# Mixture-of-experts item loop: expert weight chunks reordered into paired blocks, with hidden-block transposes done in pairs over two PSUM banks

A Trainium2 kernel in raw Bass, reviewed for correctness before it was run.

## The reference

~~~python
import jax, jax.numpy as jnp
from jax import lax
import numpy as np
D_MODEL = 1024
BATCH = 1
SEQ = 256
DEPTH = 2
D_PLE = 256
HEAD_DIM = 64
FOX_WIDTH = D_MODEL // 2
FOX_HEADS = FOX_WIDTH // HEAD_DIM
HGRN_WIDTH = D_MODEL // 2
HGRN_HEADS = HGRN_WIDTH // HEAD_DIM
HGRN_KEY_DIM = HEAD_DIM
HGRN_VAL_DIM = HEAD_DIM
D_MIX = FOX_WIDTH + HGRN_WIDTH
IN_SPLIT_SIZES = (FOX_WIDTH, FOX_WIDTH, FOX_WIDTH, FOX_HEADS, HGRN_WIDTH, HGRN_WIDTH, HGRN_WIDTH, HGRN_WIDTH)
D_IN = sum(IN_SPLIT_SIZES)
IN_SPLIT_IDX = tuple(int(v) for v in np.cumsum(IN_SPLIT_SIZES)[:-1])
Q_BLOCK = 128
CHUNK = 64
D_FF = 2816
N_EXPERTS = 8
TOP_K = 2
D_EXPERT = 3584
N_DENSE = (DEPTH + 1) // 2
N_MOE = DEPTH // 2
EPS = 1e-6
kernel_name = "hybrid_fox_hgrn2_moe_ple_trunk"
def rmsnorm(x, gain):
    xf = x.astype(jnp.float32)
    y = xf * lax.rsqrt(jnp.mean(xf * xf, axis=-1, keepdims=True) + EPS)
    return (y * gain.astype(jnp.float32)).astype(x.dtype)
def head_rmsnorm(x, gain, n_heads):
    b, s, w = x.shape
    xh = x.reshape(b, s, n_heads, w // n_heads)
    return rmsnorm(xh, gain.reshape(n_heads, w // n_heads)).reshape(b, s, w)
def forgetting_attention(q, k, v, fgate_logit, fgate_bias):
    b, s, _ = q.shape
    h, dh = FOX_HEADS, HEAD_DIM
    q = q.reshape(b, s, h, dh)
    k = k.reshape(b, s, h, dh)
    v = v.reshape(b, s, h, dh)
    log_f = jax.nn.log_sigmoid(fgate_logit.astype(jnp.float32) + fgate_bias.astype(jnp.float32))
    c = jnp.cumsum(log_f, axis=1).transpose(0, 2, 1)
    nb = s // Q_BLOCK
    q_blocks = q.reshape(b, nb, Q_BLOCK, h, dh).transpose(1, 0, 3, 2, 4)
    c_blocks = c.reshape(b, h, nb, Q_BLOCK).transpose(2, 0, 1, 3)
    starts = jnp.arange(nb, dtype=jnp.int32) * Q_BLOCK
    k_pos = jnp.arange(s, dtype=jnp.int32)
    scale = dh ** -0.5
    def attend_block(args):
        q_blk, c_blk, start = args
        logits = jnp.einsum('bhqd,bkhd->bhqk', q_blk, k, preferred_element_type=jnp.float32) * scale
        logits = logits + c_blk[..., None] - c[:, :, None, :]
        q_pos = start + jnp.arange(Q_BLOCK, dtype=jnp.int32)
        causal = k_pos[None, :] <= q_pos[:, None]
        probs = jax.nn.softmax(jnp.where(causal, logits, -jnp.inf), axis=-1)
        return jnp.einsum('bhqk,bkhd->bqhd', probs.astype(v.dtype), v)
    out = lax.map(attend_block, (q_blocks, c_blocks, starts))
    return out.transpose(1, 0, 2, 3, 4).reshape(b, s, h * dh)
def hgrn2_recurrence(q, f_logit, i_in, lower_bound):
    b, s, _ = q.shape
    h, dk, dv = HGRN_HEADS, HGRN_KEY_DIM, HGRN_VAL_DIM
    f32 = jnp.float32
    lb = lower_bound.astype(f32).reshape(h, dk)
    log_f = jnp.logaddexp(jnp.log(lb), jnp.log1p(-lb) + jax.nn.log_sigmoid(f_logit.astype(f32).reshape(b, s, h, dk)))
    key = -jnp.expm1(log_f)
    nc = s // CHUNK
    def to_chunks(a, d):
        return a.reshape(b, nc, CHUNK, h, d).transpose(1, 0, 3, 2, 4)
    q_c = to_chunks(q.astype(f32), dk)
    k_c = to_chunks(key, dk)
    v_c = to_chunks(i_in.astype(f32), dv)
    b_c = jnp.cumsum(to_chunks(log_f, dk), axis=3)
    causal = jnp.tril(jnp.ones((CHUNK, CHUNK), dtype=bool))[:, :, None]
    def chunk_step(state, inp):
        q_t, k_t, v_t, b_t = inp
        decay = jnp.exp(jnp.where(causal, b_t[:, :, :, None, :] - b_t[:, :, None, :, :], -jnp.inf))
        scores = jnp.einsum('bhtd,bhsd,bhtsd->bhts', q_t, k_t, decay)
        out = jnp.einsum('bhts,bhsv->bhtv', scores, v_t) + jnp.einsum('bhtd,bhdv->bhtv', q_t * jnp.exp(b_t), state)
        b_end = b_t[:, :, -1:, :]
        new_state = jnp.exp(b_end[:, :, 0, :])[..., None] * state + jnp.einsum('bhsd,bhsv->bhdv', k_t * jnp.exp(b_end - b_t), v_t)
        return new_state, out
    state0 = jnp.zeros((b, h, dk, dv), f32)
    _, o = lax.scan(chunk_step, state0, (q_c, k_c, v_c, b_c))
    return o.transpose(1, 0, 3, 2, 4).reshape(b, s, h * dv).astype(q.dtype)
def swiglu(u, w_gate, w_up, w_down):
    return (jax.nn.silu(u @ w_gate) * (u @ w_up)) @ w_down
def moe_swiglu(u, w_router, w_gate, w_up, w_down):
    b, s, d = u.shape
    t = u.reshape(b * s, d)
    logits = jnp.dot(t, w_router, preferred_element_type=jnp.float32)
    top_logit, top_idx = lax.top_k(logits, TOP_K)
    top_w = jax.nn.softmax(top_logit, axis=-1)
    gate = jnp.einsum('tk,tke->te', top_w, jax.nn.one_hot(top_idx, N_EXPERTS, dtype=jnp.float32)).astype(u.dtype)
    out = jnp.zeros_like(t)
    for e in range(N_EXPERTS):
        out = out + gate[:, e:e + 1] * swiglu(t, w_gate[e], w_up[e], w_down[e])
    return out.reshape(b, s, d)
def setup_inputs(seed: int = 0) -> dict:
    key = jax.random.key(seed)
    ks = jax.random.split(key, 21)
    def nrm(k, shape, scale):
        return jax.random.normal(k, shape, jnp.float32) * scale
    def gain(k, shape):
        return 1.0 + nrm(k, shape, 0.02)
    return {
        'x': nrm(ks[0], (BATCH, SEQ, D_MODEL), 1.0),
        'p': nrm(ks[1], (DEPTH, BATCH, SEQ, D_PLE), 1.0),
        'w_in': nrm(ks[2], (DEPTH, D_MODEL, D_IN), D_MODEL ** -0.5),
        'fox_gate_bias': 2.0 + nrm(ks[3], (DEPTH, FOX_HEADS), 0.5),
        'fox_out_gain': gain(ks[4], (DEPTH, FOX_WIDTH)),
        'hgrn_lb_logits': nrm(ks[5], (DEPTH, HGRN_WIDTH), 0.1),
        'hgrn_out_gain': gain(ks[6], (DEPTH, HGRN_WIDTH)),
        'w_out': nrm(ks[7], (DEPTH, D_MIX, D_MODEL), D_MIX ** -0.5),
        'mix_norm_gain': gain(ks[8], (DEPTH, D_MODEL)),
        'ffn_norm_gain': gain(ks[9], (DEPTH, D_MODEL)),
        'ple_norm_gain': gain(ks[10], (DEPTH, D_MODEL)),
        'w_ffn_gate': nrm(ks[11], (N_DENSE, D_MODEL, D_FF), D_MODEL ** -0.5),
        'w_ffn_up': nrm(ks[12], (N_DENSE, D_MODEL, D_FF), D_MODEL ** -0.5),
        'w_ffn_down': nrm(ks[13], (N_DENSE, D_FF, D_MODEL), D_FF ** -0.5),
        'w_router': nrm(ks[14], (N_MOE, D_MODEL, N_EXPERTS), D_MODEL ** -0.5),
        'w_exp_gate': nrm(ks[15], (N_MOE, N_EXPERTS, D_MODEL, D_EXPERT), D_MODEL ** -0.5),
        'w_exp_up': nrm(ks[16], (N_MOE, N_EXPERTS, D_MODEL, D_EXPERT), D_MODEL ** -0.5),
        'w_exp_down': nrm(ks[17], (N_MOE, N_EXPERTS, D_EXPERT, D_MODEL), D_EXPERT ** -0.5),
        'w_ple': nrm(ks[18], (DEPTH, D_PLE, D_MODEL), D_PLE ** -0.5),
        'w_ple_gate': nrm(ks[19], (DEPTH, D_MODEL, D_MODEL), D_MODEL ** -0.5),
        'final_norm_gain': gain(ks[20], (D_MODEL,)),
    }
def reference(x, p, w_in, fox_gate_bias, fox_out_gain, hgrn_lb_logits, hgrn_out_gain, w_out, mix_norm_gain, ffn_norm_gain, ple_norm_gain, w_ffn_gate, w_ffn_up, w_ffn_down, w_router, w_exp_gate, w_exp_up, w_exp_down, w_ple, w_ple_gate, final_norm_gain):
    lb_cum = jnp.cumsum(jax.nn.softmax(hgrn_lb_logits.astype(jnp.float32), axis=0), axis=0)
    lower_bounds = lb_cum - lb_cum[0:1]
    h = x
    for i in range(DEPTH):
        u = rmsnorm(h, mix_norm_gain[i])
        z = u @ w_in[i]
        fq, fk, fv, fg, hq, hf, hi, hg = jnp.split(z, IN_SPLIT_IDX, axis=-1)
        a_out = head_rmsnorm(forgetting_attention(fq, fk, fv, fg, fox_gate_bias[i]), fox_out_gain[i], FOX_HEADS)
        r_out = head_rmsnorm(hgrn2_recurrence(hq, hf, hi, lower_bounds[i]), hgrn_out_gain[i], HGRN_HEADS) * jax.nn.silu(hg)
        h = h + jnp.concatenate([a_out, r_out], axis=-1) @ w_out[i]
        u = rmsnorm(h, ffn_norm_gain[i])
        j = i // 2
        if i % 2 == 0:
            h = h + swiglu(u, w_ffn_gate[j], w_ffn_up[j], w_ffn_down[j])
        else:
            h = h + moe_swiglu(u, w_router[j], w_exp_gate[j], w_exp_up[j], w_exp_down[j])
        u = rmsnorm(h, ple_norm_gain[i])
        h = h + (p[i] @ w_ple[i]) * jax.nn.sigmoid(u @ w_ple_gate[i])
    return rmsnorm(h, final_norm_gain)
_drawn_inputs = setup_inputs
def setup_inputs(seed=0):
    import zlib
    import numpy as np
    out = dict(_drawn_inputs(seed))
    spreads = {}
    factors = {'hgrn_out_gain': 4.846,
     'ple_norm_gain': 40.115,
     'final_norm_gain': 25.621,
     'ffn_norm_gain': 2.877,
     'fox_out_gain': 2.723}
    for name, (base, spread) in spreads.items():
        noise = np.random.default_rng([zlib.crc32(name.encode()), seed]).standard_normal(out[name].shape)
        drawn = base * np.exp(spread * noise) if base else spread * noise
        out[name] = __import__('jax').numpy.asarray(drawn.astype(out[name].dtype))
    for name, factor in factors.items():
        out[name] = (out[name] * factor).astype(out[name].dtype)
    return out
~~~

## The kernel before

This version passed the check below.

Parts that the change does not touch are left out, as marked.

~~~python
from contextlib import ExitStack
import concourse.bass as bass
from concourse import mybir
P = 128
DEPTH = 2
SEQ = 256
TT = SEQ // P
D = 1024
KT = D // P
DPLE = 256
PKT = DPLE // P
HD = 64
NH = 8
W = NH * HD
NP = NH // 2
DIN = 7 * W + NH
DFF = 2816
NE = 8
DEX = 3584
NC = 512
HALF = KT // 2
CHUNK = HALF * NC
RAW = 7
SPLIT = 6
LEAD = 4
FFR = (DFF + NC - 1) // NC
EXR = DEX // NC
CAP = 96
MORE = (SEQ - 1) // CAP
OVER = (2 * SEQ) // (CAP + 1)
FIELDS = 7
ITEMS = NE + OVER
EPS = 1e-6
NEG = -1.0e30
LEVELS = [1, 2, 4, 8, 16, 32, 64]
NL = len(LEVELS) + 1
STEPS = len(LEVELS) + 3
ALU = mybir.AluOpType
ACT = mybir.ActivationFunctionType
F32 = mybir.dt.float32
F32R = mybir.dt.float32r
I32 = mybir.dt.int32
U32 = mybir.dt.uint32
AX = mybir.AxisListType.X
COL = dict(fq=0, fk=W, fv=2 * W, fg=3 * W, hq=3 * W + NH, hf=4 * W + NH, hi=5 * W + NH, hg=6 * W + NH)
IN_ORDER = ["hg", "hf", "hq", "fq", "fk", "hi", "fv"]
OUT_ORDER = [(1, 1), (0, 1), (0, 0), (1, 0)]
IN_TRANSPOSED = ["hf", "fq", "fk", "hq"]
ROW_NORM = lambda k: (k % 3) * DEPTH * KT + (k // 3) * KT
GAINS = DEPTH * KT
ROW_FOX = 3 * DEPTH * KT
ROW_HGRN = ROW_FOX + DEPTH * NP
ROW_LB = ROW_HGRN + DEPTH * NP
EXP_ORDER = [("g", 0, 0), ("g", 0, 1), ("u", 0, 0), ("u", 0, 1)]
for _r in range(1, EXR):
    EXP_ORDER += [(_k, _c, _h) for _k, _c in ((("g", _r), ("d", _r - 1), ("u", _r)) if _r < EXR - 1 else
                                              (("g", _r), ("u", _r), ("d", _r - 1))) for _h in range(2)]
EXP_ORDER += [("d", EXR - 1, 0), ("d", EXR - 1, 1)]
EXP_LOADS = len(EXP_ORDER)
assert EXP_LOADS % RAW == 0 and EXP_LOADS % SPLIT == 0
def ff_halves(r):
    return 2 if DFF - r * NC >= NC else 1
def static_chunks():
    order = []
    for l in range(DEPTH):
        order += [("in", l, c, hf) for c in IN_ORDER for hf in range(2)]
        order += [("out", l, n, hf) for n, hf in OUT_ORDER]
        if l == 0:
            for r in range(FFR - 1):
                order += [("fg", l, r, hf) for hf in range(2)]
                if r >= 1:
                    order += [("fd", l, r - 1, hf) for hf in range(2)]
                order += [("fu", l, r, hf) for hf in range(2)]
            order += [("fg", l, FFR - 1, 0), ("fu", l, FFR - 1, 0)]
            order += [("fd", l, FFR - 2, hf) for hf in range(2)] + [("fd", l, FFR - 1, 0)]
            order += ple_chunks(l)
    return order
def ple_chunks(l):
    return [("pe", l, 0, 0)] + [("pg", l, n, hf) for n in range(2) for hf in range(2)]
assert ff_halves(FFR - 1) == 1 and all(ff_halves(r) == 2 for r in range(FFR - 1))
QUARTERS = [(0, 0), (0, 1), (1, 0), (1, 1)]
STATIC = static_chunks()
NSTATIC = len(STATIC)
TAIL = ple_chunks(1)
TURN_NORM = [0, 2, 3, 4, 6, 7]
TURN_MIX = [1, 5]
MOE_NORM = 4
def split_before(turn):
    return 4 * turn - (4 if turn > TURN_NORM[MOE_NORM] else 0)
def step_bank(s):
    return 6 if s % 2 == 1 else 4
# ... lines 92 to 97 left out
def trunk(nc, x, p, w_in, fox_gate_bias, fox_out_gain, hgrn_lb_logits, hgrn_out_gain, w_out,
# ... lines 99 to 101 left out
    with ctx:
        def sb(name, shape, dt=F32):
            return ctx.enter_context(nc.sbuf_tensor(name, shape, dt))
        def sem(name):
            return ctx.enter_context(nc.semaphore(name))
# ... lines 107 to 123 left out
        rows = sb("rows", [P, P])
        ident = sb("ident", [P, P])
        masks = sb("masks", [P, NL, P])
        causal = sb("causal", [P, P])
# ... lines 128 to 201 left out
        psum = [ctx.enter_context(nc.psum_tensor(f"bank{i}", [P, NC], F32)) for i in range(8)]
# ... lines 203 to 207 left out
        tok = nc.dram_tensor("tok", [SEQ, D], F32).ap()
        ybuf = nc.dram_tensor("ybuf", [2 * SEQ + P, D], F32).ap()
# ... lines 210 to 261 left out
        NN = 3 * DEPTH + 1
# ... lines 263 to 384 left out
        def _(pool):
            nc.gpsimd.memset(rows[:, :], 0.0).then_inc(rows_zeroed, 1)
            nc.gpsimd.memset(eps[:, :], EPS).then_inc(eps_ready, 1)
            nc.gpsimd.memset(ident[:, :], 0.0).then_inc(ident_zeroed, 1)
            pool.wait_ge(ident_zeroed, 1)
            nc.gpsimd.affine_select(out=ident[:, :], in_=ident[:, :], compare_op=ALU.not_equal, fill=1.0,
# ... lines 391 to 431 left out
            def fetch(i, turns):
                pool.wait_ge(pool_turn, turns)
                pool.wait_ge(get_ready, i + 1)
                nc.gpsimd.tensor_tensor(idle, spare, spare, ALU.add).then_inc(pool_turn, 1)
                nc.gpsimd.indirect_dma_start(xg[0:CAP, :], None, tok, bass.IndirectOffsetOnAxis(ap=get_row[0:CAP, :], axis=0)).then_inc(xg_in, 16)
# ... lines 437 to 460 left out
        def _(act):
# ... lines 462 to 479 left out
            def hi_upto(m):
                while ahead[0] <= min(m, NSTATIC - 1):
                    n = ahead[0]
                    act.wait_ge(filled[n % RAW], 16 * fills(n))
                    if n >= SPLIT:
                        act.wait_ge(consumed, n - SPLIT + 1)
                    nc.scalar.activation(whi[:, n % SPLIT, :], raw[:, n % RAW, :], ACT.Copy).then_inc(hi_a, 1)
                    ahead[0] += 1
            def hi(n, i):
                s = NSTATIC + n
                act.wait_ge(*exp_filled(n, i))
                act.wait_ge(consumed, i * EXP_LOADS + (s - SPLIT + 1))
                nc.scalar.activation(whi[:, s % SPLIT, :], raw[:, s % RAW, :], ACT.Copy).then_inc(hi_a, 1)
            def hi_parts(turn, t):
                for q in range(2):
                    act.wait_ge(tmp_ready, 4 * turn + 2 * t + q + 1)
                    s = slice(t * P, (t + 1) * P)
                    nc.scalar.activation(uTh[:, 4 * q:4 * q + 4, s], uT[:, 4 * q:4 * q + 4, s], ACT.Copy).then_inc(uh_ready, 1)
            def unit_exp(l, u):
                act.wait_ge(nmax_ready[l], u + 1)
# ... lines 500 to 507 left out
            def pT_out(l, u):
                act.wait_ge(pT_psum[l], u + 1)
                nc.scalar.activation(probsT[u], bank(SBANK[u], 4, P), ACT.Copy).then_inc(pT_ready[l], 1)
            def head_square(l, j, b, ready, count):
                act.wait_ge(ready, count)
# ... lines 513 to 519 left out
            def head_hi(l, j):
                half, t = 1 - j // 2, j % 2
                act.wait_ge(tmp_ready, 4 * TURN_MIX[l] + j + 1)
                s = (slice(None), slice(4 * half, 4 * half + 4), slice(t * P, (t + 1) * P))
                nc.scalar.activation(uTh[s], uT[s], ACT.Copy).then_inc(uh_ready, 1)
            def mixer(l):
                first = STATIC.index(("in", l, "hg", 0))
# ... lines 527 to 550 left out
                if l == 0:
                    act.wait_ge(consts, CONSTS)
                    nc.scalar.activation(pickr[:, :, :], pick[:, :, :], ACT.Copy)
                act.wait_ge(negc_ready[l], 1)
                nc.scalar.activation(negr[:, 0, :], negc[:, :], ACT.Copy).then_inc(negh_ready, 1)
                for j, (to, scale) in enumerate(((hqT, 1.0), (qT, HD ** -0.5), (kT, 1.0))):
                    for c in range(2):
                        u = 5 + 2 * j + c
                        out_of(to[:, 2 * c:2 * c + 2, :], bank(u % 4, 2, SEQ), ACT.Copy, scale, consumed, first + u)
                        hi_upto(first + u + (4 if j == 0 and c == 0 else 5))
                for par in range(2):
                    act.wait_ge(lev[l], 2 * (STEPS - 1) + par + 1)
                    nc.scalar.activation(cross[:, par::2, :], bank(step_bank(STEPS - 1) + par, NP, P), ACT.Copy).then_inc(cross_ready[l], 1)
                hi_upto(first + 16)
                out_of(hv[:, 0, :], bank(3), ACT.Copy, 1.0, tile0_in[l], 2)
                unit_exp(l, 0)
                unit_exp(l, 1)
                out_of(hv[:, 1, :], bank(0), ACT.Copy, 1.0, consumed, first + 12)
                hi_upto(first + 17)
                pT_out(l, 0)
# ... lines 571 to 575 left out
                head_square(l, 1, HGRN_BANK[1], hgrn_o[l], 2)
                out_of(fv[:, 0, :], bank(1), ACT.Copy, 1.0, tile0_in[l], 3)
                pT_out(l, 2)
                pT_out(l, 3)
# ... lines 580 to 582 left out
                head_hi(l, 0)
                out_of(fv[:, 1, :], bank(2), ACT.Copy, 1.0, consumed, first + 14)
                pT_out(l, 4)
                pT_out(l, 5)
# ... lines 587 to 590 left out
                head_root(l, 2)
                if l == 0:
                    hi_upto(first + 18)
                else:
                    hi(0, 0)
                head_square(l, 3, FOX_BANK[1], fox_o[l], 2)
                head_root(l, 3)
                head_hi(l, 2)
                if l == 0:
                    hi_upto(first + 19)
                else:
                    hi(1, 0)
                head_hi(l, 3)
            def p_hi(l):
                act.wait_ge(pT_ps[l], 1)
                nc.scalar.activation(pT[0][:, :, :], bank(P_BANK[l], PKT, SEQ), ACT.Copy).then_inc(pT_hi[l], 1)
            def gate(l, t, n, *ready):
                act.wait_ge(*ready)
                nc.scalar.activation(sig[:, t, n * NC:(n + 1) * NC], bank(4 + 2 * t + n), ACT.Sigmoid).then_inc(ple_sig[l], 1)
            def turn_hi(i, r):
                act.wait_ge(exT_ps, i * EXR + (r + 1))
                nc.scalar.activation(exhT[r % 2][0][:, :, 0:CAP], bank(4, 4, CAP), ACT.Copy).then_inc(exT_hi, 1)
            act.wait_ge(eps_ready, 1)
            for t in range(TT):
                act.wait_ge(x_in[t], 16)
                norm(0, t)
            for t in range(TT):
                hi_upto(t)
                hi_parts(TURN_NORM[0], t)
            hi_upto(2)
            mixer(0)
            out0 = STATIC.index(("out", 0, *OUT_ORDER[0]))
            nc.scalar.preload_act_table(ACT.Sqrt)
            hi_upto(out0 + 5)
            act.wait_ge(h_ready[1], 2)
            norm(1, 0)
            hi_upto(out0 + 6)
            hi_parts(TURN_NORM[1], 0)
            hi_upto(out0 + 7)
            act.wait_ge(h_ready[1], 4)
            norm(1, 1)
            nc.scalar.preload_act_table(ACT.Silu)
            hi_upto(out0 + 8)
# ... lines 634 to 645 left out
            def hidden_hi(r):
                nt = 2 * ff_halves(r)
                hi_upto(done(("fg", 0, r + 1, 0) if r + 1 < FFR else ("fu", 0, r, ff_halves(r) - 1)) + 1)
                for t in range(TT):
                    act.wait_ge(ffT_ps, 2 * r + t + 1)
                    nc.scalar.activation(ffT[0][:, t, 0:nt, :], bank(2 + t, 4, P)[:, 0:nt, :], ACT.Copy).then_inc(ffT_hi, 1)
            silu(0)
            for r in range(1, FFR):
# ... lines 654 to 657 left out
            for t in range(TT):
                act.wait_ge(ffT_ps, 2 * (FFR - 1) + t + 1)
                nc.scalar.activation(lastT[0][:, t, :, :], bank(2 + t, 4, P)[:, 0:2, :], ACT.Copy).then_inc(ffT_hi, 1)
            nc.scalar.preload_act_table(ACT.Sqrt)
            hi_upto(pe0 + 1)
# ... lines 663 to 688 left out
            def tokens_hi(i, q):
                act.wait_ge(xT_ps, i * 2 + (q + 1))
                nc.scalar.activation(uTeh[:, 4 * q:4 * q + 4, 0:CAP], bank(TOKENS[q], 4, CAP), ACT.Copy).then_inc(euh_ready, 1)
            def last_hi(t):
                for q in range(2):
                    act.wait_ge(uT_psum, 4 * TURN_NORM[5] + 2 * t + q + 1)
                    s = slice(t * P, (t + 1) * P)
                    nc.scalar.activation(uTh[:, 4 * q:4 * q + 4, s], bank(4 + 2 * t + q, 4, P), ACT.Copy).then_inc(uh_ready, 1)
            def y_out(i):
                act.wait_ge(consumed, i * EXP_LOADS + (NSTATIC + EXP_LOADS))
                act.wait_ge(scattered, i * 16 + 16)
                for q in range(2):
                    nc.scalar.activation(ysb[0:CAP, q * NC:(q + 1) * NC], bank(5 + q)[0:CAP, :], ACT.Copy).then_inc(y_ready, 1)
            def hi_rows(t):
                nc.scalar.activation(half_rows[0][t], un[:, t, :].rearrange("p (k n) -> p k n", k=KT), ACT.Copy).then_inc(rows_hi, 1)
            nc.scalar.preload_act_table(ACT.Sqrt)
            load_p(1)
# ... lines 706 to 713 left out
            act.wait_ge(uT_psum, 4 * TURN_NORM[MOE_NORM] + 3)
            nc.scalar.activation(uT[:, 0:4, P:2 * P], bank(6, 4, P), ACT.Copy).then_inc(turned_q0, 1)
            hi(3, 0)
            act.wait_ge(un_ready, MOE_NORM * TT + 2)
            hi_rows(1)
            p_hi(1)
            nc.scalar.preload_act_table(ACT.Exp)
            act.dma_start(gainrow, ple_norm_gain[1].rearrange("(a d) -> a d", a=1).to_broadcast([P, D])).then_inc(gainrow_in, 16)
            act.dma_start(fgain, final_norm_gain.rearrange("(a d) -> a d", a=1).to_broadcast([P, D])).then_inc(fgain_in, 16)
            act.wait_ge(rdiff, 1)
            nc.scalar.activation(gexp, gdiff, ACT.Exp).then_inc(rexp, 1)
            for q in range(2):
                tokens_hi(0, q)
            act.wait_ge(scattered, 16)
            for q in range(2):
                nc.scalar.activation(ysb[:, q * NC:(q + 1) * NC], ident[:, :].unsqueeze(1).to_broadcast([P, 4, P]), ACT.Copy).then_inc(y_ready, 1)
            act.wait_ge(count_ready, 2)
            n_items = act.value_load(item_expert[0:1, ITEMS:ITEMS + 1], min_val=NE, max_val=ITEMS)
            last_item = act.value_load(item_expert[0:1, ITEMS + 1:ITEMS + 2], min_val=NE - 1, max_val=ITEMS - 1)
            def item(i, ahead):
                for n, (kind, r, hf) in enumerate(EXP_ORDER):
                    if kind == "g" and hf == 0 and r >= 1:
                        turn_hi(i, r - 1)
                    if kind == "g" and hf == 1:
                        act.wait_ge(consumed, i * EXP_LOADS + (NSTATIC + n + 1))
                        nc.scalar.activation(exs[r % 2], bank(r % 2)[0:CAP, :], ACT.Silu).then_inc(exsil, 1)
                    if n == LAST_UP:
                        act.wait_ge(consumed, i * EXP_LOADS + (NSTATIC + LAST_UP + 1))
                        tokens_hi(i + 1, 0)
                        tokens_hi(i + 1, 1)
                    if n == LAST_UP + 1:
                        turn_hi(i, EXR - 1)
                    if n + LEAD < ahead:
                        hi(n + LEAD, i)
                y_out(i)
            with act.Fori(0, last_item) as i:
                item(i, EXP_LOADS + LEAD)
            item(last_item, EXP_LOADS + 1)
            nc.scalar.preload_act_table(ACT.Sqrt)
            act.wait_ge(hacc, 1)
            norm(5, 0)
            hi(1, n_items)
            act.wait_ge(hacc, 2)
# ... lines 757 to 787 left out
        def _(dve):
            V = nc.vector
# ... lines 790 to 800 left out
            def lo_part(n):
                return V.tensor_tensor(wlo[:, n % RAW, :], raw[:, n % RAW, :], whi[:, n % SPLIT, :].bitcast(F32),
                                       ALU.subtract).then_inc(lo_ready, 1)
            def lo_upto(m):
                while split_to[0] <= min(m, NSTATIC - 1):
# ... lines 806 to 833 left out
            def lo_rows(t, k0, k1):
                dve.wait_ge(rows_hi, t + 1)
                V.tensor_tensor(half_rows[1][t][:, k0:k1, :], un[:, t, k0 * P:k1 * P].rearrange("p (k n) -> p k n", n=P),
                                half_rows[0][t][:, k0:k1, :].bitcast(F32), ALU.subtract).then_inc(rows_lo, 1)
            def gains(turn, t, row):
                gained(turn, t, row)
                gains_rest(turn, t)
            def gained(turn, t, row):
                for q in range(2):
                    dve.wait_ge(uT_psum, 4 * turn + 2 * t + q + 1)
                    g = vec[:, row[q]:row[q] + 4].unsqueeze(2).to_broadcast([P, 4, P])
                    V.tensor_tensor(uT[:, 4 * q:4 * q + 4, t * P:(t + 1) * P], bank(4 + 2 * t + q, 4, P), g,
                                    ALU.mult).then_inc(tmp_ready, 1)
            def gains_rest(turn, t):
                for q in range(2):
                    s = (slice(None), slice(4 * q, 4 * q + 4), slice(t * P, (t + 1) * P))
                    dve.wait_ge(uh_ready, split_before(turn) + 2 * t + q + 1)
                    V.tensor_tensor(uTl[s], uT[s], uTh[s].bitcast(F32), ALU.subtract).then_inc(uT_ready, 1)
            def norm_rows(k):
                return [ROW_NORM(k), ROW_NORM(k) + 4]
            top2 = top.rearrange("p (t e) -> p t e", t=TT)
            def rows_to_get(i, b):
# ... lines 856 to 858 left out
                link_row(V.tensor_scalar(get_row[0:CAP, :], row_sb[0:CAP, :], 2.0, -2.0, ALU.max, ALU.add), 8 * i + 3)
                V.tensor_scalar(get_row[0:CAP, :], get_row[0:CAP, :], 1, None, ALU.logical_shift_right).then_inc(get_ready, 1)
            def rows_to_put(i):
                link_row(V.tensor_scalar(unused[0:CAP, :], row_sb[0:CAP, :], 0.0, None, ALU.is_equal), 8 * i + 4)
# ... lines 863 to 896 left out
            def mixer(l):
# ... lines 898 to 997 left out
                def head_rest(j):
                    s = head_part(j)
                    dve.wait_ge(uh_ready, split_before(TURN_MIX[l]) + j + 1)
                    V.tensor_tensor(uTl[s], uT[s], uTh[s].bitcast(F32), ALU.subtract).then_inc(uT_ready, 1)
                lo_upto(first + 9)
                dve.wait_ge(negh_ready, l + 1)
                V.tensor_tensor(negr[:, 1, :], negc[:, :], negr[:, 0, :].bitcast(F32), ALU.subtract).then_inc(negl_ready, 1)
                dve.wait_ge(proj_a[l], 6)
                V.tensor_tensor(qP, hqT, fT, ALU.mult).then_inc(x_ready[l], 1)
# ... lines 1007 to 1063 left out
            def p_lo(l):
                dve.wait_ge(pT_hi[l], 1)
                V.tensor_tensor(pT[1][:, :, :], bank(P_BANK[l], PKT, SEQ), pT[0][:, :, :].bitcast(F32), ALU.subtract).then_inc(pT_rd[l], 1)
            def add_ple(l, t, n):
                dve.wait_ge(ple_sig[l], 2 * t + n + 1)
# ... lines 1069 to 1087 left out
            link(V.tensor_tensor(lbc, l0, l1, ALU.max))
            V.tensor_tensor(lba[:, 0:NP], l0, lbc, ALU.subtract).then_inc(dchain, 1)
            chain[0] += 1
            V.tensor_tensor(lba[:, NP:2 * NP], l1, lbc, ALU.subtract).then_inc(lb_max, 1)
            mixer(0)
            out0 = STATIC.index(("out", 0, *OUT_ORDER[0]))
# ... lines 1094 to 1117 left out
            def hidden_lo(r):
                nt = 2 * ff_halves(r)
                lo_upto(done(("fu", 0, r, ff_halves(r) - 1)) + (2 if r + 1 < FFR else 1))
                for t in range(TT):
                    dve.wait_ge(ffT_hi, 2 * r + t + 1)
                    V.tensor_tensor(ffT[1][:, t, 0:nt, :], bank(2 + t, 4, P)[:, 0:nt, :], ffT[0][:, t, 0:nt, :].bitcast(F32),
                                    ALU.subtract).then_inc(ffT_ready, 1)
            for r in range(FFR - 1):
                hidden(r)
# ... lines 1127 to 1130 left out
            for t in range(TT):
                dve.wait_ge(ffT_hi, 2 * (FFR - 1) + t + 1)
                V.tensor_tensor(lastT[1][:, t, :, :], bank(2 + t, 4, P)[:, 0:2, :], lastT[0][:, t, :, :].bitcast(F32),
                                ALU.subtract).then_inc(ffT_ready, 1)
            lo_upto(pe0)
            dve.wait_ge(first_down, 1)
# ... lines 1137 to 1184 left out
            V.tensor_tensor(selected[:, NE:2 * NE], oh1[:, NE:2 * NE], oh2[:, NE:2 * NE], ALU.add).then_inc(sel_count, 1)
            link(V.tensor_tensor(gdiff, top2[:, :, 1], top2[:, :, 0], ALU.subtract))
            V.tensor_tensor(gdiff, gdiff, ry, ALU.mult).then_inc(rdiff, 1)
            for t in range(TT):
# ... lines 1189 to 1211 left out
            def tokens_lo(i, q):
                dve.wait_ge(euh_ready, i * 2 + (q + 1))
                V.tensor_tensor(uTel[:, 4 * q:4 * q + 4, 0:CAP], bank(TOKENS[q], 4, CAP), uTeh[:, 4 * q:4 * q + 4, 0:CAP].bitcast(F32),
                                ALU.subtract).then_inc(eul_ready, 1)
            lo_rows(1, HALF, KT)
            p_lo(1)
# ... lines 1218 to 1259 left out
                link(V.scalar_tensor_tensor(h[:, t, :], back[t][:, 0, :], g1[:, t:t + 1], h[:, t, :], ALU.mult, ALU.add))
                link(V.scalar_tensor_tensor(h[:, t, :], back[t][:, 1, :], g2[:, t:t + 1], h[:, t, :], ALU.mult, ALU.add))
            def last_slots():
                link(V.tensor_scalar(tokf[0:CAP, 1:2], tokf[0:CAP, 0:1], -float(P), None, ALU.add))
                for t in range(TT):
                    V.tensor_scalar(slot_of[0:CAP, t, :], iota[0:CAP, :], tokf[0:CAP, t:t + 1], gate_of[0:CAP, :], ALU.is_equal, ALU.mult).then_inc(slot_ready, 1)
            def add_last(t):
                for q in range(2):
                    dve.wait_ge(last_y, 2 * t + q + 1)
                    hv_ = h[:, t, q * NC:(q + 1) * NC]
                    ins = V.tensor_tensor(hv_, bank(LAST_BANK[t][q]), hv_, ALU.add)
                    if q == 1:
                        ins.then_inc(hacc, 1)
            def last_rest(t):
                for q in range(2):
                    s = (slice(None), slice(4 * q, 4 * q + 4), slice(t * P, (t + 1) * P))
                    dve.wait_ge(uh_ready, split_before(TURN_NORM[5]) + 2 * t + q + 1)
                    V.tensor_tensor(uTl[s], bank(4 + 2 * t + q, 4, P), uTh[s].bitcast(F32), ALU.subtract).then_inc(uT_ready, 1)
            def item(i, ahead, between=None):
                def turn_lo(r):
                    dve.wait_ge(exT_hi, i * EXR + (r + 1))
                    V.tensor_tensor(exhT[r % 2][1][:, :, 0:CAP], bank(4, 4, CAP), exhT[r % 2][0][:, :, 0:CAP].bitcast(F32), ALU.subtract).then_inc(exT_ready, 1)
                for n, (kind, r, hf) in enumerate(EXP_ORDER):
                    if kind == "g" and hf == 0 and r >= 1:
                        turn_lo(r - 1)
                    if n == PUT_AT:
                        rows_to_put(i)
                    if n == SELECT_AT:
                        select(i + 1)
                    if n == SELECT_AT + 2:
                        rows_to_get(i + 1, 7)
                    if kind == "u" and hf == 1:
                        dve.wait_ge(exsil, i * EXR + (r + 1))
                        dve.wait_ge(consumed, i * EXP_LOADS + (NSTATIC + n + 1))
                        V.tensor_tensor(exh[r % 2], bank(2 + r % 2)[0:CAP, :], exs[r % 2], ALU.mult).then_inc(exh_ready, 1)
                    if n == LAST_UP:
                        tokens_lo(i + 1, 0)
                        tokens_lo(i + 1, 1)
                    if n == LAST_UP + 1:
                        turn_lo(EXR - 1)
                    if n + LEAD < ahead:
                        lo(n + LEAD, i)
                    if between is not None:
                        between(n)
            item(0, EXP_LOADS + LEAD, table_piece)
# ... lines 1305 to 1358 left out
        def _(pe):
            T = nc.tensor
# ... lines 1361 to 1366 left out
            def transposes(t, of=un):
                for q in range(2):
                    for c in range(4):
                        last = T.transpose(bank(4 + 2 * t + q, 4, P)[:, c, :], of[:, t, (4 * q + c) * P:(4 * q + c + 1) * P], ident[:, :])
                    last.then_inc(uT_psum, 1)
            def product(o, sth, stl, mvh, mvl, start, stop):
# ... lines 1373 to 1392 left out
            def mixer(l):
# ... lines 1394 to 1532 left out
                def first_tiles(b):
# ... lines 1534 to 1557 left out
                    pe.wait_ge(vec_in, 16 * 5)
                    T.transpose(bank(2)[:, 0:P], rows[:, :], ident[:, :]).then_inc(vec_T, 1)
                    pe.wait_ge(lo_ready, 2)
                    some(0, 1, uTh, wl1, stop=True).then_inc(tile0_in[l], 1)
# ... lines 1562 to 1567 left out
                if l == 1:
                    pe.wait_ge(uT_ready, split_before(turn) + 2)
                if l == 0:
                    first_tiles([begin(), begin()])
                else:
                    for t in range(TT):
                        if t == 1:
                            pe.wait_ge(uT_ready, split_before(turn) + 4)
                        b = begin()
                        for hf in range(2):
# ... lines 1578 to 1671 left out
            pe.wait_ge(gain_in, 16)
            T.transpose(bank(0)[:, 0:GAINS], rows[0:GAINS, :], ident[0:GAINS, 0:GAINS]).then_inc(vec_T, 1)
            norm(0, 0)
            mixer(0)
            def gate_up(kind, r, hf):
                b0 = 0 if kind == "fg" else 2
                both_tiles([bank(b0 + t) for t in range(TT)], arrived((kind, 0, r, hf)), hf, HALF)
# ... lines 1679 to 1699 left out
            for t in range(TT):
                pe.wait_ge(uT_ready, split_before(TURN_NORM[1]) + 2 * t + 2)
                for kind, b0 in (("fg", 0), ("fu", 2)):
                    for hf in range(2):
                        last = one_tile(bank(b0 + t), arrived((kind, 0, 0, hf)), t, hf, HALF)
                        if t == 1:
                            last.then_inc(consumed, 1)
                    if t == 0 and kind == "fg":
                        norm(1, 1)
            for r in range(1, FFR - 1):
# ... lines 1710 to 1716 left out
            L = FFR - 1
# ... lines 1718 to 1725 left out
            for t in range(TT):
                for hf in range(2):
# ... lines 1728 to 1730 left out
                    if t == 1:
                        last.then_inc(consumed, 1)
                    if t == 0 and hf == 0:
                        turn_hidden(L)
                if t == 1:
# ... lines 1736 to 1750 left out
            def warm(n, b=2):
                for _ in range(n):
                    T.transpose(bank(b)[:, 0:P], ident[:, :], ident[:, :])
            pe.wait_ge(small_in, 48)
            def scores_of(t):
                for k in range(KT):
                    if t == 1 and k == 0:
                        pe.wait_ge(turned_q0, 1)
                    elif t == 0 and k == 0:
                        pe.wait_ge(tmp_ready, 4 * TURN_NORM[MOE_NORM] + 2)
                    elif t == 1 and k == HALF:
                        pe.wait_ge(tmp_ready, 4 * TURN_NORM[MOE_NORM] + 3)
                    last = T.matmul(bank(t)[:, 0:NE], uT[:, k, t * P:(t + 1) * P], wr[:, k, :], start=k == 0, stop=k == KT - 1)
# ... lines 1764 to 1784 left out
            def turn_tokens(i):
                pe.wait_ge(xg_in, i * 16)
                for q in range(2):
                    for c in range(4):
                        k = 4 * q + c
                        last = T.transpose(bank(TOKENS[q], 4, CAP)[:, c, :], xg[0:CAP, k * P:(k + 1) * P], ident[0:CAP, 0:CAP])
                    last.then_inc(xT_ps, 1)
            def first_tokens(part, q, banks, done_):
# ... lines 1793 to 1796 left out
            warm(8, 0)
            pe.wait_ge(sel_ready, 2)
            pe.wait_ge(rows_hi, 2)
            first_tokens(0, 0, TOKENS, xT_ps)
            first_tokens(0, 1, TOKENS, xT_ps)
            pe.wait_ge(rows_lo, 2)
            first_tokens(1, 0, FIRST_LOW, low_ps)
            pe.wait_ge(count_ready, 2)
            n_items = pe.value_load(item_expert[0:1, ITEMS:ITEMS + 1], min_val=NE, max_val=ITEMS)
            pe.wait_ge(rows_lo, 3)
            first_tokens(1, 1, FIRST_LOW, low_ps)
            pe.wait_ge(pT_rd[1], 1)
            pe.wait_ge(first_rows, 1)
            rows_of_item(0, RANKS_ROW, first_sel.bitcast(F32))
            with pe.Fori(0, n_items) as i:
                def chunk_in(n, k):
                    pe.wait_ge(lo_ready, i * EXP_LOADS + (NSTATIC + n + 1))
                    return parts(NSTATIC + n, k)
                def turn(r):
                    pe.wait_ge(exh_ready, i * EXR + (r + 1))
                    for c in range(4):
                        last = T.transpose(bank(4, 4, CAP)[:, c, :], exh[r % 2][:, c * P:(c + 1) * P], ident[0:CAP, 0:CAP])
                    last.then_inc(exT_ps, 1)
                for n, (kind, r, hf) in enumerate(EXP_ORDER):
                    if n < 2:
                        pe.wait_ge(euh_ready, i * 2 + (n + 1))
                        pe.wait_ge(eul_ready, i * 2 + (n + 1))
                    if kind == "d":
                        if hf == 0:
                            pe.wait_ge(exT_ready, i * EXR + (r + 1))
                        if r == 0 and hf == 0:
                            pe.wait_ge(y_ready, i * 2 + 2)
                        wh, wl = chunk_in(n, 2)
                        end = n == EXP_LOADS - 1
                        for c, q in [(c, q) for c in range(2) for q in range(2)]:
                            cc = 2 * hf + c
                            s = slice(q * NC, (q + 1) * NC)
                            last = product(bank(5 + q), exhT[r % 2][0][:, cc, :], exhT[r % 2][1][:, cc, :], wh[:, c, s], wl[:, c, s],
                                           start=r == 0 and cc == 0, stop=end and c == 1)
                    else:
                        if hf == 0 and r >= 2:
                            pe.wait_ge(exh_ready, i * EXR + (r - 1))
                        wh, wl = chunk_in(n, HALF)
                        for k in range(HALF):
                            kk = hf * HALF + k
                            last = product(bank((0 if kind == "g" else 2) + r % 2), uTeh[:, kk, :], uTel[:, kk, :],
                                           wh[:, k, :], wl[:, k, :], start=kk == 0, stop=kk == KT - 1)
                    last.then_inc(consumed, 1)
                    if kind == "g" and hf == 0 and r >= 1:
                        turn(r - 1)
                    if n == SELECT_AT + 1:
                        rows_of_item(i + 1, 7, sel)
                    if n == LAST_UP:
                        turn_tokens(i + 1)
                    if n == LAST_UP + 1:
                        turn(EXR - 1)
            def tail_in(k):
                pe.wait_ge(lo_ready, n_items * EXP_LOADS + (NSTATIC + k + 1))
                return parts(NSTATIC + k, PKT if k == 0 else HALF)
            pe.wait_ge(euh_ready, n_items * 2 + 2)
            pe.wait_ge(eul_ready, n_items * 2 + 2)
            pe.wait_ge(slot_ready, TT)
            for t in range(TT):
                for q in range(2):
                    if t == 0:
                        pe.wait_ge(y_ready, n_items * 2 + (1 + q))
                    T.matmul(bank(LAST_BANK[t][q]), slot_of[0:CAP, t, :], ysb[0:CAP, q * NC:(q + 1) * NC], start=True, stop=True).then_inc(last_y, 1)
            embed(1, tail_in(0), 0)
            norm(5, 0)
            embed(1, tail_in(0), 1)
            gated(1, tail_in, lambda: None)
            pe.wait_ge(ple_sig[1], 1)
            for j, (c0, n) in enumerate(LAST_PARTS):
                for hf in range(2):
                    wh, wl = tail_in(3 + hf)
                    for k in range(HALF):
                        kk = hf * HALF + k
                        c = slice(c0 - NC, c0 - NC + n)
                        last = product(bank(LAST_GATE[j])[:, 0:n], uTh[:, kk, P:2 * P], uTl[:, kk, P:2 * P], wh[:, k, c], wl[:, k, c],
                                       start=kk == 0, stop=kk == KT - 1)
                last.then_inc(last_gate, 1)
UNITS = [(0, 0, [0, 2, 4, 6]), (0, 1, [1, 3, 5, 7]),
         (1, 0, [0, 2]), (1, 1, [1, 3]), (1, 0, [4, 6]), (1, 1, [5, 7])]
SBANK = [4, 5, 6, 7, 4, 5]
FOX_BANK = [6, 7]
HGRN_BANK = [3, 0]
P_BANK = [0, 2]
RANKS = 5
RANKS_ROW = 5
COUNTS = 4
FIRST_LOW = [6, 1]
PUT_AT = 6
GATES_AT = 9
OVER_AT = 14
LAST_UP = EXP_ORDER.index(("u", EXR - 1, 1))
SELECT_AT = LAST_UP - 12
TOKENS = [7, 3]
LAST_GATE = [7, 4]
LAST_PARTS = [(NC, NC // 2), (NC + NC // 2, NC // 2)]
LAST_BANK = [[4, 5], [7, 6]]
ZEROED = 6
CONSTS = 6 + 2 * len(LEVELS)
_INS = ['x', 'p', 'w_in', 'fox_gate_bias', 'fox_out_gain', 'hgrn_lb_logits', 'hgrn_out_gain', 'w_out',
        'mix_norm_gain', 'ffn_norm_gain', 'ple_norm_gain', 'w_ffn_gate', 'w_ffn_up', 'w_ffn_down', 'w_router',
        'w_exp_gate', 'w_exp_up', 'w_exp_down', 'w_ple', 'w_ple_gate', 'final_norm_gain']
_OUTS = [((1, SEQ, D), 'float32')]
def kernel(**inputs):
    import numpy as _np
    import concourse.bacc as _bacc
    from concourse import mybir as _mybir
    from concourse.bass_utils import run_bass_kernel_spmd as _run
    nc = _bacc.Bacc("TRN2", target_bir_lowering=False, num_devices=1, dynamic_dma_scratch_size=2048)
    arrays, args = {}, []
    for name in _INS:
        a = _np.ascontiguousarray(inputs[name])
        arrays[f"in_{name}_dram"] = a
        args.append(nc.dram_tensor(f"in_{name}_dram", a.shape, _mybir.dt.from_np(a.dtype), kind="ExternalInput").ap())
    for i, (shape, dtype) in enumerate(_OUTS):
        dt = _mybir.dt.from_np(_np.dtype(dtype))
        args.append(nc.dram_tensor(f"out_{i}_dram", shape, dt, kind="ExternalOutput").ap())
# ... lines 1917 to 1921 left out
~~~

## The change

The change regroups each expert's weight chunks so that the down projections of two hidden blocks run back to back, after the gate and up chunks of a later block. The two hidden blocks are transposed as a pair behind one gate chunk, into banks 4 and 7 (`TURN_BANK`). TensorE thus has whole gate and up chunks to work on while ScalarE and VectorE split the transposes into high and low parts. Bank 7 is shared with the row selection and the token transposes, so two waits are added and `SELECT_AT` is moved to fit the new positions.

~~~diff
--- before.py
+++ after.py
@@ -50,13 +50,16 @@
 GAINS = DEPTH * KT
 ROW_FOX = 3 * DEPTH * KT
 ROW_HGRN = ROW_FOX + DEPTH * NP
 ROW_LB = ROW_HGRN + DEPTH * NP
-EXP_ORDER = [("g", 0, 0), ("g", 0, 1), ("u", 0, 0), ("u", 0, 1)]
-for _r in range(1, EXR):
-    EXP_ORDER += [(_k, _c, _h) for _k, _c in ((("g", _r), ("d", _r - 1), ("u", _r)) if _r < EXR - 1 else
-                                              (("g", _r), ("u", _r), ("d", _r - 1))) for _h in range(2)]
-EXP_ORDER += [("d", EXR - 1, 0), ("d", EXR - 1, 1)]
+def block_chunks(*steps):
+    return [(k, r, h) for k, r in steps for h in range(2)]
+EXP_ORDER = block_chunks(("g", 0), ("u", 0), ("g", 1), ("u", 1))
+for _r in range(2, EXR, 2):
+    EXP_ORDER += block_chunks(("g", _r), ("u", _r), ("d", _r - 2), ("d", _r - 1))
+    if _r + 1 < EXR:
+        EXP_ORDER += block_chunks(("g", _r + 1), ("u", _r + 1))
+EXP_ORDER += block_chunks(("d", EXR - 1))
 EXP_LOADS = len(EXP_ORDER)
 assert EXP_LOADS % RAW == 0 and EXP_LOADS % SPLIT == 0
 def ff_halves(r):
     return 2 if DFF - r * NC >= NC else 1
@@ -608,9 +611,9 @@
                 act.wait_ge(*ready)
                 nc.scalar.activation(sig[:, t, n * NC:(n + 1) * NC], bank(4 + 2 * t + n), ACT.Sigmoid).then_inc(ple_sig[l], 1)
             def turn_hi(i, r):
                 act.wait_ge(exT_ps, i * EXR + (r + 1))
-                nc.scalar.activation(exhT[r % 2][0][:, :, 0:CAP], bank(4, 4, CAP), ACT.Copy).then_inc(exT_hi, 1)
+                nc.scalar.activation(exhT[r % 2][0][:, :, 0:CAP], bank(TURN_BANK[r % 2], 4, CAP), ACT.Copy).then_inc(exT_hi, 1)
             act.wait_ge(eps_ready, 1)
             for t in range(TT):
                 act.wait_ge(x_in[t], 16)
                 norm(0, t)
@@ -731,9 +734,10 @@
             n_items = act.value_load(item_expert[0:1, ITEMS:ITEMS + 1], min_val=NE, max_val=ITEMS)
             last_item = act.value_load(item_expert[0:1, ITEMS + 1:ITEMS + 2], min_val=NE - 1, max_val=ITEMS - 1)
             def item(i, ahead):
                 for n, (kind, r, hf) in enumerate(EXP_ORDER):
-                    if kind == "g" and hf == 0 and r >= 1:
+                    if kind == "g" and hf == 0 and r >= 2 and r % 2 == 0:
+                        turn_hi(i, r - 2)
                         turn_hi(i, r - 1)
                     if kind == "g" and hf == 1:
                         act.wait_ge(consumed, i * EXP_LOADS + (NSTATIC + n + 1))
                         nc.scalar.activation(exs[r % 2], bank(r % 2)[0:CAP, :], ACT.Silu).then_inc(exsil, 1)
@@ -1277,11 +1281,12 @@
                     V.tensor_tensor(uTl[s], bank(4 + 2 * t + q, 4, P), uTh[s].bitcast(F32), ALU.subtract).then_inc(uT_ready, 1)
             def item(i, ahead, between=None):
                 def turn_lo(r):
                     dve.wait_ge(exT_hi, i * EXR + (r + 1))
-                    V.tensor_tensor(exhT[r % 2][1][:, :, 0:CAP], bank(4, 4, CAP), exhT[r % 2][0][:, :, 0:CAP].bitcast(F32), ALU.subtract).then_inc(exT_ready, 1)
+                    V.tensor_tensor(exhT[r % 2][1][:, :, 0:CAP], bank(TURN_BANK[r % 2], 4, CAP), exhT[r % 2][0][:, :, 0:CAP].bitcast(F32), ALU.subtract).then_inc(exT_ready, 1)
                 for n, (kind, r, hf) in enumerate(EXP_ORDER):
-                    if kind == "g" and hf == 0 and r >= 1:
+                    if kind == "g" and hf == 0 and r >= 2 and r % 2 == 0:
+                        turn_lo(r - 2)
                         turn_lo(r - 1)
                     if n == PUT_AT:
                         rows_to_put(i)
                     if n == SELECT_AT:
@@ -1814,9 +1819,9 @@
                     return parts(NSTATIC + n, k)
                 def turn(r):
                     pe.wait_ge(exh_ready, i * EXR + (r + 1))
                     for c in range(4):
-                        last = T.transpose(bank(4, 4, CAP)[:, c, :], exh[r % 2][:, c * P:(c + 1) * P], ident[0:CAP, 0:CAP])
+                        last = T.transpose(bank(TURN_BANK[r % 2], 4, CAP)[:, c, :], exh[r % 2][:, c * P:(c + 1) * P], ident[0:CAP, 0:CAP])
                     last.then_inc(exT_ps, 1)
                 for n, (kind, r, hf) in enumerate(EXP_ORDER):
                     if n < 2:
                         pe.wait_ge(euh_ready, i * 2 + (n + 1))
@@ -1841,13 +1846,17 @@
                             kk = hf * HALF + k
                             last = product(bank((0 if kind == "g" else 2) + r % 2), uTeh[:, kk, :], uTel[:, kk, :],
                                            wh[:, k, :], wl[:, k, :], start=kk == 0, stop=kk == KT - 1)
                     last.then_inc(consumed, 1)
-                    if kind == "g" and hf == 0 and r >= 1:
+                    if kind == "g" and hf == 0 and r >= 2 and r % 2 == 0:
+                        if r == EXR - 1:
+                            pe.wait_ge(get_ready, i + 2)
+                        turn(r - 2)
                         turn(r - 1)
                     if n == SELECT_AT + 1:
                         rows_of_item(i + 1, 7, sel)
                     if n == LAST_UP:
+                        pe.wait_ge(exT_ready, i * EXR + (EXR - 1))
                         turn_tokens(i + 1)
                     if n == LAST_UP + 1:
                         turn(EXR - 1)
             def tail_in(k):
@@ -1888,10 +1897,11 @@
 PUT_AT = 6
 GATES_AT = 9
 OVER_AT = 14
 LAST_UP = EXP_ORDER.index(("u", EXR - 1, 1))
-SELECT_AT = LAST_UP - 12
+SELECT_AT = LAST_UP - 9
 TOKENS = [7, 3]
+TURN_BANK = [4, 7]
 LAST_GATE = [7, 4]
 LAST_PARTS = [(NC, NC // 2), (NC + NC // 2, NC // 2)]
 LAST_BANK = [[4, 5], [7, 6]]
 ZEROED = 6
~~~

## The check

The check is the build for the chip, then a run in the instruction-level simulator with its race detector on. The run must end, and the outputs must be finite and agree with the reference within bounds. The ways it can end:

A. it passes
B. a data race: two accesses to the same memory (SBUF, PSUM or DRAM) that nothing orders, a PSUM bank conflict among them
C. a semaphore race: a wait that different increments can meet, or an increment or clear that is not ordered with a wait and can change what the wait sees
D. deadlock or hang: instructions wait on each other for ever, whether the build finds the cycle, the simulator stops, or the run times out
E. NaN or inf turns up in an output or on the way
F. wrong values: finite, but they differ from the reference by more than the check allows
G. a read of memory that was never written or still holds another tile's data, or an access out of bounds
H. the build refuses the kernel: no space, an operand or instruction that the hardware rules do not allow, or a check of the builder such as low-precision accumulation
I. the chip stops the program with an error

## The review, before the run

**Order, with numbers.** EXR is 7. The new `EXP_ORDER` is:
- g0 0-1, u0 2-3, g1 4-5, u1 6-7
- g2 8-9, u2 10-11, d0 12-13, d1 14-15, g3 16-17, u3 18-19
- g4 20-21, u4 22-23, d2 24-25, d3 26-27, g5 28-29, u5 30-31
- g6 32-33, u6 34-35, d4 36-37, d5 38-39, d6 40-41

There are 42 chunks, so both divisibility asserts hold. `LAST_UP` is 35 and `SELECT_AT` is 26. Turns 0 and 1 follow chunk 8, turns 2 and 3 follow 20, turns 4 and 5 follow 32, and turn 6 follows 36.

**Bank 4.** Turn 2 follows d0's wait on `exT_ready` (7i+1). Turn 4 follows d2's wait (7i+3). Turn 6 follows d4's wait (7i+5). Safe.

**Bank 7.**
- Turn 1 comes after the `euh_ready` and `eul_ready` waits at n < 2, so the token readers are done.
- Turn 3 comes after d1's wait (7i+2).
- `rows_of_item(i + 1, 7, sel)` at n = 27 comes after d3's wait (7i+4).
- Turn 5 comes after `pe.wait_ge(get_ready, i + 2)`, which `rows_to_get(i + 1, 7)` meets.
- `turn_tokens` comes after the new wait on `exT_ready` 7i+6.

All safe.

**Banks 0-3.** The `exh_ready` wait at `hf == 0 and r >= 2` covers reuse two blocks later. Turns 5 and 6 wait for `exh_ready` 7i+6 and 7i+7, which covers the next item and token bank 3. Safe.

**Banks 5 and 6.** d0 still waits for `y_ready` and starts the accumulation; d6 ends it. Safe.

**exs and exh.** exh[0] for r = 6 is written after chunk 35 is consumed, and turn 4 was issued after chunk 32. The other reuses are ordered in the same way, though the margins differ. Safe.

**Deadlock.** VectorE selects at 26, TensorE answers after 27 and VectorE reads at 28. Chunk 27's low part was made at VectorE step 23, so no cycle forms. The turn waits need only multiplications from earlier steps. `get_ready` counts 1 for item 0 plus one per item, so i+2 is reached in every trip.

**exhT, the place that deserves the least trust.** There are two buffer pairs, chosen by `r % 2`. Blocks 4 and 6 therefore share `exhT[0]`.
- Turns 2 to 5 are safe: d0 to d3 are finished in TensorE program order before the turn that lets their buffers be rewritten.
- Turn 6 is different. `if n == LAST_UP + 1: turn(EXR - 1)` now fires at n = 36, between the two halves of d4.
- The old order had d5 at that place, which uses `exhT[1]`, and d4 was already over.

Tracing the new trip:
1. TensorE multiplies d4 half 0 from `exhT[0]`, rows cc 0 and 1.
2. It transposes block 6 into bank 4 and increments `exT_ps` to 7i+7.
3. It goes on to chunk 37, which reads `exhT[0][0][:, cc, :]` and `exhT[0][1][:, cc, :]` for cc = 2 and 3.

ScalarE's `turn_hi(i, EXR - 1)` waits only for `exT_ps` 7i+7. It then writes all four columns of `exhT[0][0]`. VectorE's `turn_lo` follows on `exT_hi` and writes `exhT[0][1]`.

Nothing orders these writes with chunk 37's reads:
- ScalarE's strongest `consumed` wait before that write is the one at `LAST_UP`, for chunk 35.
- Chunk 37's `lo_ready` was met at VectorE step 33.
- The next `exT_ready` wait on TensorE is d5's, at n = 38.

So d4's second half can multiply block 6's activations by block 4's weights. The accesses are unordered whatever the timing, already in item 0. A detector that follows semaphores should report it before any output is compared. Without one, the result would be finite wrong values.

**Numerics and shapes.** The sum over blocks is unchanged apart from grouping, and both turn banks have the same `[4, CAP]` view. No fault found.

Chances: A 3%, B 89%, C 1%, D 2%, E 0.5%, F 3%, G 0.5%, H 0.5%, I 0.5%.

Forecast: B

## The result

The version failed with a data race.

~~~text
RaceCondition: Single-core race (core 0)
WRITE(hTr) without proper synchronization with prior op READ(hTr) which is PE instruction #3460, but this WRITE is only synchronized with PE instructions through #3455.
Prior Instruction I-8137 :  PE Matmult out=[dt.float32@bank6_set:[[512, 128], [1, 512]]] in=[dt.float32r@wlo_49_set+12800:[[14336, 128], [1, 512]], dt.float32r@hTr_set+256:[[2048, 128], [1, 128]]] start_tensor_calc=False stop_tensor_calc=False tile_size=(128, 128) tile_position=(0, 0) 
Current Instruction I-1898 : ACT Activation wait:S[exT_ps]>=R[Activation_tmp_1895] out=[dt.float32r@hTr_set:[[2048, 128], [128, 4], [1, 96]]] in=[dt.float32@bank4_set:[[512, 128], [1, 384]], 0, 1, 0] func=ActivationFunctionType.Copy  update:S[exT_hi]++1
~~~

## The repair

A later version passed the same check. Against the failing version:

~~~diff
--- before.py
+++ after.py
@@ -739,19 +739,19 @@
                         turn_hi(i, r - 2)
                         turn_hi(i, r - 1)
                     if kind == "g" and hf == 1:
                         act.wait_ge(consumed, i * EXP_LOADS + (NSTATIC + n + 1))
                         nc.scalar.activation(exs[r % 2], bank(r % 2)[0:CAP, :], ACT.Silu).then_inc(exsil, 1)
                     if n == LAST_UP:
                         act.wait_ge(consumed, i * EXP_LOADS + (NSTATIC + LAST_UP + 1))
                         tokens_hi(i + 1, 0)
                         tokens_hi(i + 1, 1)
-                    if n == LAST_UP + 1:
+                    if n == LAST_UP + 2:
                         turn_hi(i, EXR - 1)
                     if n + LEAD < ahead:
                         hi(n + LEAD, i)
                 y_out(i)
             with act.Fori(0, last_item) as i:
                 item(i, EXP_LOADS + LEAD)
             item(last_item, EXP_LOADS + 1)
             nc.scalar.preload_act_table(ACT.Sqrt)
             act.wait_ge(hacc, 1)
@@ -1294,19 +1294,19 @@
                     if n == SELECT_AT + 2:
                         rows_to_get(i + 1, 7)
                     if kind == "u" and hf == 1:
                         dve.wait_ge(exsil, i * EXR + (r + 1))
                         dve.wait_ge(consumed, i * EXP_LOADS + (NSTATIC + n + 1))
                         V.tensor_tensor(exh[r % 2], bank(2 + r % 2)[0:CAP, :], exs[r % 2], ALU.mult).then_inc(exh_ready, 1)
                     if n == LAST_UP:
                         tokens_lo(i + 1, 0)
                         tokens_lo(i + 1, 1)
-                    if n == LAST_UP + 1:
+                    if n == LAST_UP + 2:
                         turn_lo(EXR - 1)
                     if n + LEAD < ahead:
                         lo(n + LEAD, i)
                     if between is not None:
                         between(n)
             item(0, EXP_LOADS + LEAD, table_piece)
             dve.wait_ge(table_ready, 1)
             dve.wait_ge(count_ready, 2)
             n_items = dve.value_load(item_expert[0:1, ITEMS:ITEMS + 1], min_val=NE, max_val=ITEMS)
@@ -1851,19 +1851,19 @@
                         if r == EXR - 1:
                             pe.wait_ge(get_ready, i + 2)
                         turn(r - 2)
                         turn(r - 1)
                     if n == SELECT_AT + 1:
                         rows_of_item(i + 1, 7, sel)
                     if n == LAST_UP:
                         pe.wait_ge(exT_ready, i * EXR + (EXR - 1))
                         turn_tokens(i + 1)
-                    if n == LAST_UP + 1:
+                    if n == LAST_UP + 2:
                         turn(EXR - 1)
             def tail_in(k):
                 pe.wait_ge(lo_ready, n_items * EXP_LOADS + (NSTATIC + k + 1))
                 return parts(NSTATIC + k, PKT if k == 0 else HALF)
             pe.wait_ge(euh_ready, n_items * 2 + 2)
             pe.wait_ge(eul_ready, n_items * 2 + 2)
             pe.wait_ge(slot_ready, TT)
             for t in range(TT):
                 for q in range(2):
~~~

## Which parts matter

Each of these was run through the same check:

- only the part of the repair at lines 748 to 748 (from `if n == LAST_UP + 1:`) of the failing version: failed with a data race, as before
- only the part of the repair at lines 1303 to 1303 (from `if n == LAST_UP + 1:`) of the failing version: failed with a data race, as before
- only the part of the repair at lines 1860 to 1860 (from `if n == LAST_UP + 1:`) of the failing version: passed the check

## Why

**The lines.** The fault is the unchanged condition `if n == LAST_UP + 1:` with `turn(EXR - 1)` under the new `EXP_ORDER`. `LAST_UP` is found by index, so it moved from 37 to 35 by itself.

In the old order, chunk 38 (`LAST_UP + 1`) was the first half of d5. That block uses `exhT[1]`, and d4 had ended at chunk 31. In the new order, chunk 36 is the first half of d4 and chunk 37 the second. Blocks 4 and 6 share `exhT[0]`, because the pair is chosen by `r % 2`.

**The order of events.**
1. TensorE multiplies chunk 36, then transposes block 6 into bank 4 and raises `exT_ps`.
2. It goes on to chunk 37, which reads `exhT[0]` at cc = 2 and 3.
3. ScalarE's `turn_hi(i, EXR - 1)` waits only for that `exT_ps` value, then writes all four columns of `exhT[0][0]`.

Program order on TensorE puts chunk 37 after the increment, so the wait covers none of its reads. ScalarE's strongest earlier `consumed` wait reaches only through chunk 35.

**The message.** The write is the `turn_hi` activation: it waits on `exT_ps`, reads `bank4_set` and writes `hTr_set` from offset 0.

The read is at `hTr_set+256`, which is 2 × 128, so cc = 2. Its output is bank 6, so q = 1. The weight offset is 12800 = 6 × 2048 + 512, which is slot 6, c = 0, q = 1. `NSTATIC` is 74 (56 chunks for layer 0 and 18 for layer 1), and (74 + 37) % 7 = 6. Among second halves of down blocks only chunk 37 falls in slot 6, and `EXP_LOADS` is a multiple of 7, so this holds in every trip.

The write is ordered through PE instruction #3455 and the read is #3460, five later. That fits reads placed just after the transposes.

**The repair.** All three edits change `LAST_UP + 1` to `LAST_UP + 2`. The runs of parts decide between them: line 1860, on TensorE, passes alone; line 748 (ScalarE) alone and line 1303 (VectorE) alone still fail with a data race.

With line 1860, the transposes come after chunk 37's products. The increment on the last transpose then comes after every d4 read, so the existing `exT_ps` wait orders ScalarE's write, and `exT_hi` carries that on to VectorE's write of `exhT[0][1]`. This is a cure: the last read now precedes the signal.

Moving ScalarE's call one step later adds no covering wait. At step 36 its `hi(40)` waits for `consumed` through chunk 34. Moving VectorE's call leaves ScalarE's write as it was. These two edits only keep the three engines' loops at the same position.

Line 1860 alone does not hang either: ScalarE then waits at its step 36, but chunk 37's high and low parts were requested at step 33.

**Not settled.** The message does not name the trip. The code makes the accesses unordered in every trip, item 0 included. The body of `product` is left out, so which reads lie between #3455 and #3460 cannot be listed. Whether values would have been wrong is not run.

## On a chip

It can do harm: TensorE and ScalarE run independent instruction streams ordered only by semaphores, as the Trainium skill's "Trainium Architecture — The Big Picture" states, and here no semaphore holds the write back until chunk 37's reads are done. If ScalarE's write lands before chunk 37 has loaded its operands, block 6's activations meet block 4's weights and the sum is wrong. How often the timing would let this happen is not shown.

## The review in hindsight

The forecast was right, and so was the place. The deciding step was to read `if n == LAST_UP + 1: turn(EXR - 1)` against the new numbering: it "now fires at n = 36, between the two halves of d4". The review then compared this with the old order, where d5 on `exhT[1]` stood there.

It also looked for anything else that might hold ScalarE back and found only the `consumed` wait for chunk 35. The tool named the same pair: a ScalarE write gated by `exT_ps`, and a TensorE read at cc = 2. The banks, counts and deadlock paths it called safe fit the repaired version, which passed with turn 6 moved one step and the rest unchanged.

## What to carry to other kernels

When a schedule table is reordered, re-derive every position written as an offset from one entry, such as `LAST_UP + 1`, and ask which block now stands there and which buffer of the pair it uses. A semaphore that an engine raises covers that engine's own reads of an old buffer only if those reads come before the increment in its program order. Where a signal frees a shared buffer, check that it comes after the last read; moving the waiting engine's call to a later loop step orders nothing beyond the waits it passes, and here moving ScalarE's call alone left the race, as the run of that part showed.
